# A change to a kernel

A Trainium2 kernel in Tile. Each change is traced through the code before it is run; then its result is given, and at the end why.

## The inputs

From the reference program:

~~~python
D_MODEL = 2048
BATCH = 1
SEQ = 512
DEPTH = 1
CHUNK = 64
Q_BLOCK = 128
SB_HEADS = 8
SB_HEAD_DIM = 128
SB_WIDTH = SB_HEADS * SB_HEAD_DIM
SGU_GROUPS = 8
SGU_GROUP_DIM = 128
SGU_WIDTH = SGU_GROUPS * SGU_GROUP_DIM
SGU_LEN = 128
D_FF = 4 * D_MODEL
IN_COLS = 3 * SB_WIDTH + 2 * SGU_WIDTH + 2 * D_MODEL
EPS = 1e-6
kernel_name = "hybrid_stickbreak_sgu_block"
_drawn_inputs = setup_inputs
def setup_inputs(seed: int = 0) -> dict:
    key = jax.random.key(seed)
    ks = jax.random.split(key, 16)
    f32 = jnp.float32
    nrm = lambda k, shape, s: jax.random.normal(k, shape, f32) * s
    return {
        "x": nrm(ks[0], (BATCH, SEQ, D_MODEL), 1.0),
        "g_mix": 1.0 + nrm(ks[1], (DEPTH, D_MODEL), 0.05),
        "w_in": nrm(ks[2], (DEPTH, D_MODEL, IN_COLS), D_MODEL ** -0.5),
        "g_q": 1.0 + nrm(ks[3], (DEPTH, SB_HEADS, SB_HEAD_DIM), 0.05),
        "g_k": 1.0 + nrm(ks[4], (DEPTH, SB_HEADS, SB_HEAD_DIM), 0.05),
        "sgu_ln_g": 1.0 + nrm(ks[5], (DEPTH, SGU_WIDTH), 0.05),
        "sgu_ln_b": nrm(ks[6], (DEPTH, SGU_WIDTH), 0.02),
        "w_spatial": nrm(ks[7], (DEPTH, SGU_GROUPS, SGU_LEN, SGU_LEN), SGU_LEN ** -0.5),
        "b_spatial": 1.0 + nrm(ks[8], (DEPTH, SGU_GROUPS, SGU_LEN), 0.05),
        "w_oa": nrm(ks[9], (DEPTH, SB_WIDTH, D_MODEL), SB_WIDTH ** -0.5),
        "w_ob": nrm(ks[10], (DEPTH, SGU_WIDTH, D_MODEL), SGU_WIDTH ** -0.5),
        "w_out": nrm(ks[11], (DEPTH, D_MODEL, D_MODEL), D_MODEL ** -0.5),
        "g_ff": 1.0 + nrm(ks[12], (DEPTH, D_MODEL), 0.05),
        "w_ff1": nrm(ks[13], (DEPTH, D_MODEL, D_FF), D_MODEL ** -0.5),
        "w_ff2": nrm(ks[14], (DEPTH, D_FF, D_MODEL), D_FF ** -0.5),
    }
def setup_inputs(seed=0):
    import zlib
    import numpy as np
    out = dict(_drawn_inputs(seed))
    spreads = {}
    factors = {'g_q': 7.947, 'g_k': 7.617, 'sgu_ln_g': 3.799, 'sgu_ln_b': 8.0, 'b_spatial': 3.626}
    for name, (base, spread) in spreads.items():
        noise = np.random.default_rng([zlib.crc32(name.encode()), seed]).standard_normal(out[name].shape)
        drawn = base * np.exp(spread * noise) if base else spread * noise
        out[name] = __import__('jax').numpy.asarray(drawn.astype(out[name].dtype))
    for name, factor in factors.items():
        out[name] = (out[name] * factor).astype(out[name].dtype)
    return out
~~~

## The kernel

This version passes the check below.

~~~python
from contextlib import ExitStack
import concourse.bass as bass
import concourse.tile as tile
from concourse import mybir
from concourse.masks import make_identity
from concourse._compat import with_exitstack
F32 = mybir.dt.float32
F32R = mybir.dt.float32r
AF = mybir.ActivationFunctionType
ALU = mybir.AluOpType
AX = mybir.AxisListType
P = 128
D = 2048
S = 512
NTB = S // P
KT = D // P
HEADS = 8
SBW = 1024
SGW = 1024
GROUPS = 8
DFF = 4 * D
EPS = 1e-6
CK = 2
W = 512
@with_exitstack
def tile_hybrid_layer(ctx: ExitStack, tc: tile.TileContext, x, g_mix, w_in, g_q, g_k, ln_g, ln_b,
                      w_sp, b_sp, w_oa, w_ob, w_out, g_ff, w_ff1, w_ff2, out):
    nc = tc.nc
    const = ctx.enter_context(tc.tile_pool(name="const", bufs=1))
    wpool = ctx.enter_context(tc.tile_pool(name="wpool", bufs=3))
    small = ctx.enter_context(tc.tile_pool(name="small", bufs=8))
    slots = ctx.enter_context(tc.tile_pool(name="slots", bufs=80))
    ps_acc = ctx.enter_context(tc.tile_pool(name="ps_acc", bufs=6, space=bass.MemoryType.PSUM))
    ps_aux = ctx.enter_context(tc.tile_pool(name="ps_aux", bufs=2, space=bass.MemoryType.PSUM))
    def slot(name, dt=F32):
        return slots.tile([P, 512], dt, name=name, tag="slot")
    def acc(name):
        return ps_acc.tile([P, 512], F32, name=name, tag="acc")
    def aux(name):
        return ps_aux.tile([P, 512], F32, name=name, tag="aux")
    def tiny(n, name):
        return small.tile([P, n], F32, name=name, tag=f"tiny{n}")
    def f32(ap):
        return ap.bitcast(F32)
    def mm3(o, lh, rh, start, stop):
        nc.tensor.matmul(o, lhsT=lh[0], rhs=rh[0], start=start, stop=False)
        nc.tensor.matmul(o, lhsT=lh[0], rhs=rh[1], start=False, stop=False)
        nc.tensor.matmul(o, lhsT=lh[1], rhs=rh[0], start=False, stop=stop)
    state = {"load": None}
    def weight(wap, kt, c0):
        raw = wpool.tile([P, CK, W], F32, name="w_raw", tag="w_raw")
        state["load"] = nc.sync.dma_start(
            out=raw, in_=wap[kt * P:(kt + CK) * P, c0:c0 + W].rearrange("(k p) c -> p k c", p=P))
        hi = wpool.tile([P, CK, W], F32R, name="w_hi", tag="w_hi")
        nc.scalar.copy(out=hi, in_=raw)
        lo = wpool.tile([P, CK, W], F32R, name="w_lo", tag="w_lo")
        nc.vector.tensor_tensor(out=lo, in0=raw, in1=f32(hi), op=ALU.subtract)
        return hi, lo
    def split(src, name, scale=None):
        hi, lo = slot(name + "_hi", F32R), slot(name + "_lo", F32R)
        split_to(hi, lo, src, scale)
        return hi, lo
    def split_to(hi, lo, src, scale=None):
        if scale is None:
            nc.scalar.copy(out=hi, in_=src)
            nc.vector.tensor_tensor(out=lo, in0=src, in1=f32(hi), op=ALU.subtract)
        else:
            nc.scalar.activation(out=hi, in_=src, func=AF.Copy, scale=scale)
            nc.vector.scalar_tensor_tensor(out=lo, in0=src, scalar=scale, in1=f32(hi),
                                           op0=ALU.mult, op1=ALU.subtract)
    def by_token(wap, c0, lhs, nk, evac, name):
        o = [acc(name) for _ in range(NTB)]
        for kt in range(0, nk, CK):
            hi, lo = weight(wap, kt, c0)
            for tb in range(NTB):
                for k in range(CK):
                    a = [part[:, tb * P:(tb + 1) * P] for part in lhs(kt + k)]
                    mm3(o[tb], a, (hi[:, k, :], lo[:, k, :]), kt + k == 0, kt + k == nk - 1)
        for tb in range(NTB):
            evac(tb, o[tb])
    def by_column(wap, c0, rhs, nk, evac, name):
        o = [acc(name) for _ in range(W // P)]
        for kt in range(0, nk, CK):
            hi, lo = weight(wap, kt, c0)
            for c in range(W // P):
                for k in range(CK):
                    a = [part[:, k, c * P:(c + 1) * P] for part in (hi, lo)]
                    mm3(o[c], a, rhs(kt + k), kt + k == 0, kt + k == nk - 1)
        for c in range(W // P):
            evac(c, o[c])
    ident = const.tile([P, P], F32, name="ident")
    make_identity(nc, ident)
    ones = const.tile([P, P], F32, name="ones")
    nc.gpsimd.memset(ones, 1.0)
    past = const.tile([P, P], F32, name="past")
    nc.gpsimd.memset(past, 1.0)
    nc.gpsimd.affine_select(out=past, in_=past, compare_op=ALU.is_gt, fill=0.0, base=0,
                            pattern=[[-1, P]], channel_multiplier=1)
    later = const.tile([P, S], F32, name="later")
    nc.gpsimd.memset(later, 0.0)
    nc.gpsimd.affine_select(out=later[:, S - P:], in_=later[:, S - P:], compare_op=ALU.is_gt,
                            fill=1.0, base=0, pattern=[[-1, P]], channel_multiplier=1)
    mhalf = const.tile([P, 4], F32, name="mhalf")
    nc.gpsimd.memset(mhalf, -0.5)
    def rsqrt(ms, n, name):
        r = tiny(n, name)
        nc.gpsimd.tensor_tensor(out=r, in0=ms, in1=mhalf[:, :n], op=ALU.pow)
        return r
    xq = {}
    def load_x(q):
        for tb in range(NTB):
            t = slot("xq")
            nc.sync.dma_start(out=t, in_=x[tb * P:(tb + 1) * P, q * 512:(q + 1) * 512])
            xq[tb, q] = t
    load_x(0)
    gains = const.tile([48, P], F32, name="gains")
    nc.sync.dma_start(out=gains[0:16, :], in_=g_mix.rearrange("o (k p) -> (o k) p", p=P))
    nc.sync.dma_start(out=gains[16:32, :], in_=g_ff.rearrange("o (k p) -> (o k) p", p=P))
    nc.sync.dma_start(out=gains[32:40, :], in_=g_q[0])
    nc.sync.dma_start(out=gains[40:48, :], in_=g_k[0])
    gp = aux("gp")
    nc.tensor.transpose(out=gp[:, :48], in_=gains, identity=ident[:48, :48])
    gT = const.tile([P, 48], F32, name="gT")
    nc.vector.tensor_copy(out=gT, in_=gp[:, :48])
    for q in range(1, 4):
        load_x(q)
    hT = []
    for kt in range(KT):
        t = aux("xT")
        for tb in range(NTB):
            c = (kt % 4) * P
            nc.tensor.transpose(out=t[:, tb * P:(tb + 1) * P], in_=xq[tb, kt // 4][:, c:c + P],
                                identity=ident)
        hT.append(split(t, "hT", gT[:, kt:kt + 1]))
    hT_of = lambda k: hT[k]
    ss = const.tile([P, NTB, 4], F32, name="ss")
    for q in range(4):
        for tb in range(NTB):
            sq = slot("sq")
            nc.scalar.activation(out=sq, in_=xq[tb, q], func=AF.Square,
                                 accum_out=ss[:, tb, q:q + 1])
    ms = tiny(4, "ms")
    nc.vector.tensor_reduce(out=ms, in_=ss, axis=AX.X, op=ALU.add)
    nc.vector.tensor_scalar(out=ms, in0=ms, scalar1=1.0 / D, scalar2=EPS, op0=ALU.mult, op1=ALU.add)
    rstd = const.tile([P, NTB], F32, name="rstd")
    nc.gpsimd.tensor_tensor(out=rstd, in0=ms, in1=mhalf, op=ALU.pow)
    rp = aux("rp")
    for tb in range(NTB):
        dg = slot("dg")
        nc.vector.tensor_scalar(out=dg[:, :P], in0=ident, scalar1=rstd[:, tb:tb + 1], scalar2=None,
                                op0=ALU.mult)
        nc.tensor.matmul(rp[:, tb * P:(tb + 1) * P], lhsT=ones, rhs=dg[:, :P], start=True, stop=True)
    rstd_b = const.tile([P, S], F32, name="rstd_b")
    nc.vector.tensor_copy(out=rstd_b, in_=rp)
    win = w_in[0]
    oT = []
    for half in range(2):
        def heads_of(c0, g0, name):
            n = []
            def evac(tb, o):
                raw = slot(name + "_raw")
                nc.scalar.activation(out=raw, in_=o, func=AF.Copy, scale=rstd[:, tb:tb + 1])
                sq = slot("sq")
                nc.gpsimd.tensor_tensor(out=sq, in0=raw, in1=raw, op=ALU.mult)
                m = tiny(4, "m")
                nc.vector.tensor_reduce(out=m, in_=sq.rearrange("p (h d) -> p h d", d=P), axis=AX.X,
                                        op=ALU.add)
                nc.vector.tensor_scalar(out=m, in0=m, scalar1=1.0 / P, scalar2=EPS, op0=ALU.mult,
                                        op1=ALU.add)
                r = rsqrt(m, 4, "r")
                nq = slot(name + "_n")
                nc.vector.tensor_tensor(out=nq.rearrange("p (h d) -> p h d", d=P),
                                        in0=raw.rearrange("p (h d) -> p h d", d=P),
                                        in1=r.unsqueeze(2).to_broadcast([P, 4, P]), op=ALU.mult)
                n.append(nq)
            by_token(win, c0 + half * W, hT_of, KT, evac, name)
            parts = []
            for h in range(4):
                t = aux(name + "T")
                for tb in range(NTB):
                    nc.tensor.transpose(out=t[:, tb * P:(tb + 1) * P], in_=n[tb][:, h * P:(h + 1) * P],
                                        identity=ident)
                g = g0 + half * 4 + h
                parts.append(split(t, name + "T", gT[:, g:g + 1]))
            return parts
        qT = heads_of(0, 32, "q")
        kT = heads_of(SBW, 40, "k")
        v = []
        by_token(win, 2 * SBW + half * W, hT_of, KT,
                 lambda tb, o, v=v: v.append(split(o, "v", rstd[:, tb:tb + 1])), "v")
        scale = float(P) ** -0.5
        for h in range(4):
            a = []
            for tb in range(NTB):
                n = (tb + 1) * P
                z = aux("z")
                mm3(z[:, :n], [q[:, tb * P:n] for q in qT[h]], [k[:, :n] for k in kT[h]], True, True)
                beta, keep = slot("beta"), slot("keep")
                nc.scalar.activation(out=beta[:, :n], in_=z[:, :n], func=AF.Sigmoid, scale=scale)
                nc.scalar.activation(out=keep[:, :n], in_=z[:, :n], func=AF.Sigmoid, scale=-scale)
                rest = small.tile([P, S + 1], F32, name="rest", tag="rest", bufs=2)
                nc.gpsimd.memset(rest[:, n:n + 1], 1.0)
                nc.vector.tensor_tensor_scan(out=rest[:, :n][:, ::-1], data0=keep[:, :n][:, ::-1],
                                             data1=later[:, S - n:][:, ::-1], initial=1.0,
                                             op0=ALU.mult, op1=ALU.max)
                nc.gpsimd.tensor_tensor(out=beta[:, n - P:n], in0=beta[:, n - P:n], in1=past,
                                        op=ALU.mult)
                at = slot("a")
                nc.vector.tensor_tensor(out=at[:, :n], in0=beta[:, :n], in1=rest[:, 1:n + 1],
                                        op=ALU.mult)
                a.append(at)
            aT = []
            for sb in range(NTB):
                t = aux("aT")
                for tb in range(sb, NTB):
                    nc.tensor.transpose(out=t[:, tb * P:(tb + 1) * P], in_=a[tb][:, sb * P:(sb + 1) * P],
                                        identity=ident)
                hi, lo = slot("aT_hi", F32R), slot("aT_lo", F32R)
                split_to(hi[:, sb * P:], lo[:, sb * P:], t[:, sb * P:])
                aT.append((hi, lo))
            o = aux("o")
            for sb in range(NTB):
                mm3(o[:, sb * P:], [p[:, h * P:(h + 1) * P] for p in v[sb]],
                    [p[:, sb * P:] for p in aT[sb]], sb == 0, sb == NTB - 1)
            oT.append(split(o, "oT"))
    def gate(c0, name):
        g = []
        def evac(c, o):
            s = slot(name)
            nc.vector.tensor_tensor(out=s, in0=o, in1=rstd_b, op=ALU.mult)
            nc.scalar.activation(out=s, in_=s, func=AF.Sigmoid)
            g.append(s)
        by_column(win, c0, hT_of, KT, evac, name)
        return g
    GA = 3 * SBW + 2 * SGW
    merged_a = []
    for j in range(D // W):
        g = gate(GA + j * W, "ga")
        def evac_a(c, o):
            m = slot("merged_a")
            nc.vector.tensor_tensor(out=m, in0=o, in1=g[c], op=ALU.mult)
            merged_a.append(m)
        by_column(w_oa[0], j * W, lambda k: oT[k], SBW // P, evac_a, "ya")
    vg = {}
    VS = 3 * SBW + SGW
    for half in range(2):
        def evac_v(tb, o):
            t = slot("vg")
            nc.scalar.activation(out=t, in_=o, func=AF.Gelu, scale=rstd[:, tb:tb + 1])
            vg[tb, half] = t
        by_token(win, VS + half * W, hT_of, KT, evac_v, "vg")
    ref = state["load"]
    lng, lnb = [], []
    with tc.issue_after(ref.ins):
        for half in range(2):
            for src, dst, nm in ((ln_g, lng, "lng"), (ln_b, lnb, "lnb")):
                t = slot(nm)
                nc.sync.dma_start(out=t, in_=src[:, half * W:(half + 1) * W].to_broadcast([P, W]))
                dst.append(t)
    vn = {}
    for tb in range(NTB):
        st = tiny(12, "st")
        for half in range(2):
            nc.vector.bn_stats(out=st[:, half * 6:half * 6 + 6], in_=vg[tb, half])
        mv = tiny(2, "mv")
        nc.vector.bn_aggr(out=mv, in_=st)
        ve = tiny(1, "ve")
        nc.vector.tensor_scalar(out=ve, in0=mv[:, 1:2], scalar1=EPS, scalar2=None, op0=ALU.add)
        r = rsqrt(ve, 1, "r")
        for half in range(2):
            t = vg[tb, half]
            y = slot("y")
            nc.vector.tensor_scalar(out=y, in0=t, scalar1=mv[:, 0:1], scalar2=r, op0=ALU.subtract,
                                    op1=ALU.mult)
            nc.gpsimd.tensor_tensor(out=y, in0=y, in1=lng[half], op=ALU.mult)
            nc.gpsimd.tensor_tensor(out=y, in0=y, in1=lnb[half], op=ALU.add)
            vn[tb, half] = split(y, "vn")
    u = []
    for half in range(2):
        def evac_u(c, o):
            t = slot("u")
            nc.vector.tensor_tensor(out=t, in0=o, in1=rstd_b, op=ALU.mult)
            nc.scalar.activation(out=t, in_=t, func=AF.Gelu)
            u.append(t)
        by_column(win, 3 * SBW + half * W, hT_of, KT, evac_u, "u")
    wsT = []
    with tc.issue_after(ref.ins):
        ws, bs = [], []
        for half in range(2):
            t = slot("ws")
            nc.sync.dma_start(out=t.rearrange("p (g j) -> p g j", g=4),
                              in_=w_sp[0, half * 4:half * 4 + 4].rearrange("g i j -> i g j"))
            ws.append(t)
            t = slot("bs")
            nc.sync.dma_start(out=t, in_=b_sp.rearrange("o g i -> o (g i)")[:, half * W:(half + 1) * W]
                              .to_broadcast([P, W]))
            bs.append(t)
    for half in range(2):
        t = aux("wsT")
        for g in range(4):
            nc.tensor.transpose(out=t[:, g * P:(g + 1) * P], in_=ws[half][:, g * P:(g + 1) * P],
                                identity=ident)
        m = slot("wsm")
        nc.vector.tensor_copy(out=m[:64, :], in_=t[:64, :])
        m3 = m.rearrange("p (g i) -> p g i", g=4)
        nc.vector.memset(m3[64:, :, :64], 0.0)
        nc.vector.tensor_copy(out=m3[64:, :, 64:], in_=t.rearrange("p (g i) -> p g i", g=4)[64:, :, 64:])
        wsT.append(split(m, "wsT"))
    sT = []
    for g in range(GROUPS):
        half, c = g // 4, (g % 4) * P
        o = aux("mix")
        for tb in range(NTB):
            mm3(o[:, tb * P:(tb + 1) * P], [p[:, c:c + P] for p in vn[tb, half]],
                [p[:, c:c + P] for p in wsT[half]], True, True)
        t = slot("smix")
        nc.vector.tensor_tensor(out=t.rearrange("p (b i) -> p b i", b=NTB),
                                in0=o.rearrange("p (b i) -> p b i", b=NTB),
                                in1=bs[half][:, c:c + P].unsqueeze(1).to_broadcast([P, NTB, P]),
                                op=ALU.add)
        nc.gpsimd.tensor_tensor(out=t, in0=t, in1=u[g], op=ALU.mult)
        sT.append(split(t, "sT"))
    mT = []
    for j in range(D // W):
        g = gate(GA + D + j * W, "gb")
        def evac_b(c, o):
            m = slot("merged")
            nc.vector.tensor_tensor(out=m, in0=o, in1=g[c], op=ALU.mult)
            nc.gpsimd.tensor_tensor(out=m, in0=m, in1=merged_a[j * 4 + c], op=ALU.add)
            mT.append(split(m, "mT"))
        by_column(w_ob[0], j * W, lambda k: sT[k], SGW // P, evac_b, "yb")
    x2 = {}
    h2T = []
    ss2 = const.tile([P, NTB, 4], F32, name="ss2")
    for j in range(D // W):
        def evac_x(tb, o):
            t = x2[tb, j]
            nc.vector.tensor_tensor(out=t, in0=o, in1=t, op=ALU.add)
            sq = slot("sq")
            nc.scalar.activation(out=sq, in_=t, func=AF.Square, accum_out=ss2[:, tb, j:j + 1])
        ref = state["load"]
        with tc.issue_after(ref.ins):
            for tb in range(NTB):
                t = slot("x2")
                nc.sync.dma_start(out=t, in_=x[tb * P:(tb + 1) * P, j * W:(j + 1) * W])
                x2[tb, j] = t
        by_token(w_out[0], j * W, lambda k: mT[k], KT, evac_x, "xo")
        for c in range(4):
            t = aux("x2T")
            for tb in range(NTB):
                nc.tensor.transpose(out=t[:, tb * P:(tb + 1) * P], in_=x2[tb, j][:, c * P:(c + 1) * P],
                                    identity=ident)
            k = 16 + j * 4 + c
            h2T.append(split(t, "h2T", gT[:, k:k + 1]))
    ms2 = tiny(4, "ms2")
    nc.vector.tensor_reduce(out=ms2, in_=ss2, axis=AX.X, op=ALU.add)
    nc.vector.tensor_scalar(out=ms2, in0=ms2, scalar1=1.0 / D, scalar2=EPS, op0=ALU.mult, op1=ALU.add)
    rr = const.tile([P, NTB], F32, name="rr")
    nc.vector.reciprocal(out=rr, in_=ms2)
    NF = 2
    for f in range(DFF // (NF * W)):
        act = []
        def evac_f(c, o):
            t = slot("relu")
            nc.scalar.activation(out=t, in_=o, func=AF.Relu)
            nc.vector.tensor_tensor(out=t, in0=t, in1=t, op=ALU.mult)
            act.append(split(t, "act"))
        for i in range(NF):
            by_column(w_ff1[0], (f * NF + i) * W, lambda k: h2T[k], KT, evac_f, "f1")
        for j in range(D // W):
            def evac_y(tb, o):
                t = x2[tb, j]
                nc.vector.scalar_tensor_tensor(out=t, in0=o, scalar=rr[:, tb:tb + 1], in1=t,
                                               op0=ALU.mult, op1=ALU.add)
                if f == DFF // (NF * W) - 1:
                    nc.sync.dma_start(out=out[tb * P:(tb + 1) * P, j * W:(j + 1) * W], in_=t)
            by_token(w_ff2[0][f * NF * W:(f + 1) * NF * W, :], j * W, lambda k: act[k], NF * W // P,
                     evac_y, "f2")
_INS = ["x", "g_mix", "w_in", "g_q", "g_k", "sgu_ln_g", "sgu_ln_b", "w_spatial", "b_spatial",
        "w_oa", "w_ob", "w_out", "g_ff", "w_ff1", "w_ff2"]
def kernel(**inputs):
    import numpy as np
    import concourse.bacc as bacc
    from concourse.bass_utils import run_bass_kernel_spmd as run
    nc = bacc.Bacc("TRN2", target_bir_lowering=False, num_devices=1)
    arrays, args = {}, {}
    for name in _INS:
        a = np.ascontiguousarray(inputs[name])
        arrays[f"in_{name}_dram"] = a
        args[name] = nc.dram_tensor(f"in_{name}_dram", a.shape, mybir.dt.from_np(a.dtype),
                                    kind="ExternalInput").ap()
    out = nc.dram_tensor("out_0_dram", (S, D), F32, kind="ExternalOutput").ap()
    args["x"] = args["x"][0]
    with tile.TileContext(nc) as tc:
        tile_hybrid_layer(tc, *[args[n] for n in _INS], out)
    r = run(nc, [arrays], core_ids=[0])
    return r.results[0]["out_0_dram"].reshape(1, S, D)
~~~

## The check

Each version is built for the chip and then run in the instruction-level simulator with its race detector on. The run must end, and the outputs must be finite and agree with the reference within bounds. A version can fail by a data race, a semaphore race, a deadlock, NaN or inf, wrong values, a read of memory that it has not written, or a refusal by the build. The simulator fills memory that was never written with NaN and refuses most reads of bytes that still belong to an earlier tile. Tile gives a tile its slot at its first write; tiles of one tag take their slots in the order in which the code first writes them, while other ready work may be reordered; a deadlock over slots is found when the kernel is built.

## Change 1, to the kernel above

~~~diff
--- before.py
+++ after.py
@@ -1,3 +1,4 @@
+import collections
 from contextlib import ExitStack
 import concourse.bass as bass
 import concourse.tile as tile
@@ -29,7 +30,7 @@
     const = ctx.enter_context(tc.tile_pool(name="const", bufs=1))
     wpool = ctx.enter_context(tc.tile_pool(name="wpool", bufs=3))
     small = ctx.enter_context(tc.tile_pool(name="small", bufs=8))
-    slots = ctx.enter_context(tc.tile_pool(name="slots", bufs=80))
+    slots = ctx.enter_context(tc.tile_pool(name="slots", bufs=76))
     ps_acc = ctx.enter_context(tc.tile_pool(name="ps_acc", bufs=6, space=bass.MemoryType.PSUM))
     ps_aux = ctx.enter_context(tc.tile_pool(name="ps_aux", bufs=2, space=bass.MemoryType.PSUM))
     def slot(name, dt=F32):
@@ -47,6 +48,13 @@
         nc.tensor.matmul(o, lhsT=lh[0], rhs=rh[1], start=False, stop=False)
         nc.tensor.matmul(o, lhsT=lh[1], rhs=rh[0], start=False, stop=stop)
     state = {"load": None}
+    behind = collections.deque()
+    def step():
+        if behind:
+            behind.popleft()()
+    def flush():
+        while behind:
+            step()
     def weight(wap, kt, c0):
         raw = wpool.tile([P, CK, W], F32, name="w_raw", tag="w_raw")
         state["load"] = nc.sync.dma_start(
@@ -76,6 +84,7 @@
                 for k in range(CK):
                     a = [part[:, tb * P:(tb + 1) * P] for part in lhs(kt + k)]
                     mm3(o[tb], a, (hi[:, k, :], lo[:, k, :]), kt + k == 0, kt + k == nk - 1)
+            step()
         for tb in range(NTB):
             evac(tb, o[tb])
     def by_column(wap, c0, rhs, nk, evac, name):
@@ -86,6 +95,7 @@
                 for k in range(CK):
                     a = [part[:, k, c * P:(c + 1) * P] for part in (hi, lo)]
                     mm3(o[c], a, rhs(kt + k), kt + k == 0, kt + k == nk - 1)
+            step()
         for c in range(W // P):
             evac(c, o[c])
     ident = const.tile([P, P], F32, name="ident")
@@ -122,107 +132,125 @@
     nc.tensor.transpose(out=gp[:, :48], in_=gains, identity=ident[:48, :48])
     gT = const.tile([P, 48], F32, name="gT")
     nc.vector.tensor_copy(out=gT, in_=gp[:, :48])
-    for q in range(1, 4):
-        load_x(q)
     hT = []
-    for kt in range(KT):
-        t = aux("xT")
+    def load_h(q):
+        for kt in range(4 * q, 4 * q + 4):
+            t = aux("xT")
+            for tb in range(NTB):
+                c = (kt % 4) * P
+                nc.tensor.transpose(out=t[:, tb * P:(tb + 1) * P], in_=xq[tb, q][:, c:c + P],
+                                    identity=ident)
+            hT.append(split(t, "hT", gT[:, kt:kt + 1]))
+    def hT_of(k):
+        if k == len(hT):
+            load_h(k // 4)
+        return hT[k]
+    ss = const.tile([P, NTB, 4], F32, name="ss")
+    rstd = const.tile([P, NTB], F32, name="rstd")
+    rstd_b = const.tile([P, S], F32, name="rstd_b")
+    def scale_of_x():
+        for q in range(4):
+            for tb in range(NTB):
+                sq = slot("sq")
+                nc.scalar.activation(out=sq, in_=xq[tb, q], func=AF.Square,
+                                     accum_out=ss[:, tb, q:q + 1])
+        ms = tiny(4, "ms")
+        nc.vector.tensor_reduce(out=ms, in_=ss, axis=AX.X, op=ALU.add)
+        nc.vector.tensor_scalar(out=ms, in0=ms, scalar1=1.0 / D, scalar2=EPS, op0=ALU.mult, op1=ALU.add)
+        nc.gpsimd.tensor_tensor(out=rstd, in0=ms, in1=mhalf, op=ALU.pow)
+        rp = aux("rp")
         for tb in range(NTB):
-            c = (kt % 4) * P
-            nc.tensor.transpose(out=t[:, tb * P:(tb + 1) * P], in_=xq[tb, kt // 4][:, c:c + P],
-                                identity=ident)
-        hT.append(split(t, "hT", gT[:, kt:kt + 1]))
-    hT_of = lambda k: hT[k]
-    ss = const.tile([P, NTB, 4], F32, name="ss")
-    for q in range(4):
-        for tb in range(NTB):
+            dg = slot("dg")
+            nc.vector.tensor_scalar(out=dg[:, :P], in0=ident, scalar1=rstd[:, tb:tb + 1], scalar2=None,
+                                    op0=ALU.mult)
+            nc.tensor.matmul(rp[:, tb * P:(tb + 1) * P], lhsT=ones, rhs=dg[:, :P], start=True, stop=True)
+        nc.vector.tensor_copy(out=rstd_b, in_=rp)
+    behind.extend([lambda: load_x(1), lambda: None, lambda: load_x(2), lambda: None,
+                   lambda: load_x(3), lambda: None, scale_of_x])
+    win = w_in[0]
+    oT = [None] * HEADS
+    scale = float(P) ** -0.5
+    def heads_of(c0, g0, half, name):
+        n, parts = [], []
+        def evac(tb, o):
+            raw = slot(name + "_raw")
+            nc.scalar.activation(out=raw, in_=o, func=AF.Copy, scale=rstd[:, tb:tb + 1])
             sq = slot("sq")
-            nc.scalar.activation(out=sq, in_=xq[tb, q], func=AF.Square,
-                                 accum_out=ss[:, tb, q:q + 1])
-    ms = tiny(4, "ms")
-    nc.vector.tensor_reduce(out=ms, in_=ss, axis=AX.X, op=ALU.add)
-    nc.vector.tensor_scalar(out=ms, in0=ms, scalar1=1.0 / D, scalar2=EPS, op0=ALU.mult, op1=ALU.add)
-    rstd = const.tile([P, NTB], F32, name="rstd")
-    nc.gpsimd.tensor_tensor(out=rstd, in0=ms, in1=mhalf, op=ALU.pow)
-    rp = aux("rp")
-    for tb in range(NTB):
-        dg = slot("dg")
-        nc.vector.tensor_scalar(out=dg[:, :P], in0=ident, scalar1=rstd[:, tb:tb + 1], scalar2=None,
-                                op0=ALU.mult)
-        nc.tensor.matmul(rp[:, tb * P:(tb + 1) * P], lhsT=ones, rhs=dg[:, :P], start=True, stop=True)
-    rstd_b = const.tile([P, S], F32, name="rstd_b")
-    nc.vector.tensor_copy(out=rstd_b, in_=rp)
-    win = w_in[0]
-    oT = []
-    for half in range(2):
-        def heads_of(c0, g0, name):
-            n = []
-            def evac(tb, o):
-                raw = slot(name + "_raw")
-                nc.scalar.activation(out=raw, in_=o, func=AF.Copy, scale=rstd[:, tb:tb + 1])
-                sq = slot("sq")
-                nc.gpsimd.tensor_tensor(out=sq, in0=raw, in1=raw, op=ALU.mult)
-                m = tiny(4, "m")
-                nc.vector.tensor_reduce(out=m, in_=sq.rearrange("p (h d) -> p h d", d=P), axis=AX.X,
-                                        op=ALU.add)
-                nc.vector.tensor_scalar(out=m, in0=m, scalar1=1.0 / P, scalar2=EPS, op0=ALU.mult,
-                                        op1=ALU.add)
-                r = rsqrt(m, 4, "r")
-                nq = slot(name + "_n")
-                nc.vector.tensor_tensor(out=nq.rearrange("p (h d) -> p h d", d=P),
-                                        in0=raw.rearrange("p (h d) -> p h d", d=P),
-                                        in1=r.unsqueeze(2).to_broadcast([P, 4, P]), op=ALU.mult)
-                n.append(nq)
-            by_token(win, c0 + half * W, hT_of, KT, evac, name)
-            parts = []
-            for h in range(4):
-                t = aux(name + "T")
-                for tb in range(NTB):
-                    nc.tensor.transpose(out=t[:, tb * P:(tb + 1) * P], in_=n[tb][:, h * P:(h + 1) * P],
-                                        identity=ident)
-                g = g0 + half * 4 + h
-                parts.append(split(t, name + "T", gT[:, g:g + 1]))
-            return parts
-        qT = heads_of(0, 32, "q")
-        kT = heads_of(SBW, 40, "k")
-        v = []
-        by_token(win, 2 * SBW + half * W, hT_of, KT,
-                 lambda tb, o, v=v: v.append(split(o, "v", rstd[:, tb:tb + 1])), "v")
-        scale = float(P) ** -0.5
-        for h in range(4):
-            a = []
-            for tb in range(NTB):
+            nc.gpsimd.tensor_tensor(out=sq, in0=raw, in1=raw, op=ALU.mult)
+            m = tiny(4, "m")
+            nc.vector.tensor_reduce(out=m, in_=sq.rearrange("p (h d) -> p h d", d=P), axis=AX.X,
+                                    op=ALU.add)
+            nc.vector.tensor_scalar(out=m, in0=m, scalar1=1.0 / P, scalar2=EPS, op0=ALU.mult,
+                                    op1=ALU.add)
+            r = rsqrt(m, 4, "r")
+            raw3 = raw.rearrange("p (h d) -> p h d", d=P)
+            nc.vector.tensor_tensor(out=raw3, in0=raw3, in1=r.unsqueeze(2).to_broadcast([P, 4, P]),
+                                    op=ALU.mult)
+            n.append(raw)
+        by_token(win, c0 + half * W, hT_of, KT, evac, name)
+        def head(h):
+            t = aux(name + "T")
+            for tb in range(NTB):
+                nc.tensor.transpose(out=t[:, tb * P:(tb + 1) * P], in_=n[tb][:, h * P:(h + 1) * P],
+                                    identity=ident)
+            g = g0 + half * 4 + h
+            parts.append(split(t, name + "T", gT[:, g:g + 1]))
+        behind.extend([lambda h=h: head(h) for h in range(4)])
+        return parts
+    def attention(half, qT, kT, v):
+        a, aT = {}, {}
+        def weights(h):
+            room = {0: ("a", 384), 1: ("b", 0), 2: ("a", 0), 3: ("c", 0)}
+            beta = {k: slot("beta") for k in "abc"}
+            for tb in (3, 2, 1, 0):
                 n = (tb + 1) * P
+                key, c = room[tb]
                 z = aux("z")
                 mm3(z[:, :n], [q[:, tb * P:n] for q in qT[h]], [k[:, :n] for k in kT[h]], True, True)
-                beta, keep = slot("beta"), slot("keep")
-                nc.scalar.activation(out=beta[:, :n], in_=z[:, :n], func=AF.Sigmoid, scale=scale)
+                b = beta[key][:, c:c + n]
+                keep = slot("keep")
                 nc.scalar.activation(out=keep[:, :n], in_=z[:, :n], func=AF.Sigmoid, scale=-scale)
+                nc.scalar.activation(out=b, in_=z[:, :n], func=AF.Sigmoid, scale=scale)
                 rest = small.tile([P, S + 1], F32, name="rest", tag="rest", bufs=2)
                 nc.gpsimd.memset(rest[:, n:n + 1], 1.0)
                 nc.vector.tensor_tensor_scan(out=rest[:, :n][:, ::-1], data0=keep[:, :n][:, ::-1],
                                              data1=later[:, S - n:][:, ::-1], initial=1.0,
                                              op0=ALU.mult, op1=ALU.max)
-                nc.gpsimd.tensor_tensor(out=beta[:, n - P:n], in0=beta[:, n - P:n], in1=past,
-                                        op=ALU.mult)
-                at = slot("a")
-                nc.vector.tensor_tensor(out=at[:, :n], in0=beta[:, :n], in1=rest[:, 1:n + 1],
-                                        op=ALU.mult)
-                a.append(at)
-            aT = []
+                nc.gpsimd.tensor_tensor(out=b[:, n - P:], in0=b[:, n - P:], in1=past, op=ALU.mult)
+                nc.vector.tensor_tensor(out=b, in0=b, in1=rest[:, 1:n + 1], op=ALU.mult)
+                a[h, tb] = b
+        def turn(h):
+            hi = {k: slot("aT_hi", F32R) for k in "abc"}
+            lo = {k: slot("aT_lo", F32R) for k in "abc"}
             for sb in range(NTB):
                 t = aux("aT")
                 for tb in range(sb, NTB):
-                    nc.tensor.transpose(out=t[:, tb * P:(tb + 1) * P], in_=a[tb][:, sb * P:(sb + 1) * P],
-                                        identity=ident)
-                hi, lo = slot("aT_hi", F32R), slot("aT_lo", F32R)
-                split_to(hi[:, sb * P:], lo[:, sb * P:], t[:, sb * P:])
-                aT.append((hi, lo))
+                    nc.tensor.transpose(out=t[:, tb * P:(tb + 1) * P],
+                                        in_=a[h, tb][:, sb * P:(sb + 1) * P], identity=ident)
+                key, c = {0: ("a", 0), 1: ("b", 0), 2: ("c", 0), 3: ("b", 384)}[sb]
+                n = S - sb * P
+                parts = hi[key][:, c:c + n], lo[key][:, c:c + n]
+                split_to(*parts, t[:, sb * P:])
+                aT[h, sb] = parts
+        def product(h):
             o = aux("o")
             for sb in range(NTB):
-                mm3(o[:, sb * P:], [p[:, h * P:(h + 1) * P] for p in v[sb]],
-                    [p[:, sb * P:] for p in aT[sb]], sb == 0, sb == NTB - 1)
-            oT.append(split(o, "oT"))
+                mm3(o[:, sb * P:], [p[:, h * P:(h + 1) * P] for p in v[sb]], aT[h, sb],
+                    sb == 0, sb == NTB - 1)
+            oT[half * 4 + h] = split(o, "oT")
+        steps = []
+        for h in range(4):
+            steps.append([lambda h=h: weights(h)])
+            steps.append(([lambda h=h: product(h - 1)] if h else []) + [lambda h=h: turn(h)])
+        steps.append([lambda: product(3)])
+        return [lambda fs=fs: [f() for f in fs] for fs in steps]
+    for half in range(2):
+        qT = heads_of(0, 32, half, "q")
+        kT = heads_of(SBW, 40, half, "k")
+        v = []
+        by_token(win, 2 * SBW + half * W, hT_of, KT,
+                 lambda tb, o, v=v: v.append(split(o, "v", rstd[:, tb:tb + 1])), "v")
+        behind.extend(attention(half, qT, kT, v))
     def gate(c0, name):
         g = []
         def evac(c, o):
@@ -234,8 +262,10 @@
         return g
     GA = 3 * SBW + 2 * SGW
     merged_a = []
+    ga = [gate(GA, "ga"), gate(GA + W, "ga")]
+    flush()
     for j in range(D // W):
-        g = gate(GA + j * W, "ga")
+        g = ga[j] if j < 2 else gate(GA + j * W, "ga")
         def evac_a(c, o):
             m = slot("merged_a")
             nc.vector.tensor_tensor(out=m, in0=o, in1=g[c], op=ALU.mult)
@@ -258,7 +288,7 @@
                 nc.sync.dma_start(out=t, in_=src[:, half * W:(half + 1) * W].to_broadcast([P, W]))
                 dst.append(t)
     vn = {}
-    for tb in range(NTB):
+    def normed(tb):
         st = tiny(12, "st")
         for half in range(2):
             nc.vector.bn_stats(out=st[:, half * 6:half * 6 + 6], in_=vg[tb, half])
@@ -275,6 +305,7 @@
             nc.gpsimd.tensor_tensor(out=y, in0=y, in1=lng[half], op=ALU.mult)
             nc.gpsimd.tensor_tensor(out=y, in0=y, in1=lnb[half], op=ALU.add)
             vn[tb, half] = split(y, "vn")
+    behind.extend([lambda tb=tb: normed(tb) for tb in range(NTB)])
     u = []
     for half in range(2):
         def evac_u(c, o):
@@ -295,7 +326,7 @@
             nc.sync.dma_start(out=t, in_=b_sp.rearrange("o g i -> o (g i)")[:, half * W:(half + 1) * W]
                               .to_broadcast([P, W]))
             bs.append(t)
-    for half in range(2):
+    def spatial(half):
         t = aux("wsT")
         for g in range(4):
             nc.tensor.transpose(out=t[:, g * P:(g + 1) * P], in_=ws[half][:, g * P:(g + 1) * P],
@@ -304,10 +335,11 @@
         nc.vector.tensor_copy(out=m[:64, :], in_=t[:64, :])
         m3 = m.rearrange("p (g i) -> p g i", g=4)
         nc.vector.memset(m3[64:, :, :64], 0.0)
-        nc.vector.tensor_copy(out=m3[64:, :, 64:], in_=t.rearrange("p (g i) -> p g i", g=4)[64:, :, 64:])
+        nc.vector.tensor_copy(out=m3[64:, :, 64:],
+                              in_=t.rearrange("p (g i) -> p g i", g=4)[64:, :, 64:])
         wsT.append(split(m, "wsT"))
     sT = []
-    for g in range(GROUPS):
+    def mixed(g):
         half, c = g // 4, (g % 4) * P
         o = aux("mix")
         for tb in range(NTB):
@@ -320,9 +352,14 @@
                                 op=ALU.add)
         nc.gpsimd.tensor_tensor(out=t, in0=t, in1=u[g], op=ALU.mult)
         sT.append(split(t, "sT"))
+    flush()
+    spatial(0)
+    spatial(1)
+    behind.extend([lambda g=g: mixed(g) for g in range(GROUPS)])
     mT = []
     for j in range(D // W):
         g = gate(GA + D + j * W, "gb")
+        flush()
         def evac_b(c, o):
             m = slot("merged")
             nc.vector.tensor_tensor(out=m, in0=o, in1=g[c], op=ALU.mult)
@@ -345,13 +382,14 @@
                 nc.sync.dma_start(out=t, in_=x[tb * P:(tb + 1) * P, j * W:(j + 1) * W])
                 x2[tb, j] = t
         by_token(w_out[0], j * W, lambda k: mT[k], KT, evac_x, "xo")
-        for c in range(4):
+        def turned(c, j=j):
             t = aux("x2T")
             for tb in range(NTB):
                 nc.tensor.transpose(out=t[:, tb * P:(tb + 1) * P], in_=x2[tb, j][:, c * P:(c + 1) * P],
                                     identity=ident)
             k = 16 + j * 4 + c
             h2T.append(split(t, "h2T", gT[:, k:k + 1]))
+        behind.extend([lambda c=c, turned=turned: turned(c) for c in range(4)])
     ms2 = tiny(4, "ms2")
     nc.vector.tensor_reduce(out=ms2, in_=ss2, axis=AX.X, op=ALU.add)
     nc.vector.tensor_scalar(out=ms2, in0=ms2, scalar1=1.0 / D, scalar2=EPS, op0=ALU.mult, op1=ALU.add)
@@ -391,7 +429,7 @@
                                     kind="ExternalInput").ap()
     out = nc.dram_tensor("out_0_dram", (S, D), F32, kind="ExternalOutput").ap()
     args["x"] = args["x"][0]
-    with tile.TileContext(nc) as tc:
+    with tile.TileContext(nc, schedule_with_timeline_sim=True) as tc:
         tile_hybrid_layer(tc, *[args[n] for n in _INS], out)
     r = run(nc, [arrays], core_ids=[0])
     return r.results[0]["out_0_dram"].reshape(1, S, D)
~~~

### Trace

1. Hunks, in order.
- Import of `collections`.
- `slots` goes from `bufs=80` to `bufs=76` (one tag, "slot", 2 KiB per partition each).
- `behind`, `step`, `flush`: a queue of deferred code, popped once per weight trip in `by_token` and `by_column`.
- x loads, transposes to `hT`, `ss`/`rstd`/`rstd_b` become lazy or deferred.
- `heads_of` normalises `raw` in place, and its transposes are deferred.
- Attention is split into `weights`, `turn`, `product`; three tiles hold the triangles.
- Two `ga` gates are computed ahead of a `flush()`.
- `normed`, `spatial`, `mixed`, `turned` become functions, mostly deferred.
- `schedule_with_timeline_sim=True`.

2. Does `hT_of` read `xq` before it is loaded? The first `by_token` has nk=16, CK=2, so 8 trips. Trip 0: `k == len(hT)` at 0 calls `load_h(0)`, using the tiles of `load_x(0)`. The step after trip 0 is `load_x(1)`. Trip 2 (k=4) calls `load_h(1)`. The step after trip 2 is `load_x(2)`, and trip 4 (k=8) uses it. The step after trip 4 is `load_x(3)`, and trip 6 (k=12) uses it. The step after trip 6 is `scale_of_x`, which writes `rstd` before the q `evac` reads it. Later calls have k below 16, the final length. Sound.

3. Are deferred heads complete before attention indexes them? The four q heads run in trips 0-3 of k, the k heads in trips 0-3 of v. `attention` queues 9 steps. For half 0, eight run in the next q pass and `product(3)` at the first k trip, before the new q heads, since the deque is first-in first-out. For half 1, eight run in `gate(GA)`, the ninth in `gate(GA + W)`, then `flush()`. `half`, `qT`, `kT`, `v` are function arguments, so rebinding in the loop does not reach them. `oT` is indexed and full before `ya`.

4. Are the packed triangles disjoint and written before being read? `weights`: tb 3 in c 0:512, tb 2 in a 0:384, tb 1 in b 0:256, tb 0 in a 384:512. `turn`: sb 0 in a 0:512, sb 1 in b 0:384, sb 2 in c 0:256, sb 3 in b 384:512. Widths 512, 384, 256, 128 match `o[:, sb * P:]`. Columns outside these are never read. In `product`, the sb=0 matmul covers all 512 columns with `start`, then the others add, and the group is alone in its bank. No fault.

5. Do the in-place operations on `raw3` and `b` shift elements? Input and output APs are identical, so each element maps to itself. The Trainium skill's page on the Vector engine warns of partial overlap, which is absent here.

6. Slots, early phases. `hT` takes 16 pairs, 32 slots; 16 `xq` tiles make 48, plus one transient. Half 1 before attention: `hT` 32, `oT` 8, q 8, k 8, v 8 = 64. `weights(0)` adds 3 beta and one keep: 68, then head 0's q and k parts (4) and the keep go: 63. `turn(0)` adds 6: 69, then 66. `weights(1)` reaches 70. Later heads stay lower. All within 76.

7. Slots, gates and `ya`. After `product(3)`: 32 + 16 `oT` + 4 `ga` = 52; the second gate gives 56. At j=3: 32 + 16 + 12 `merged_a` + 4 gate + 1 = 65. Then `oT` is dead: `hT` 32 + `merged_a` 16 = 48. `vg` 8 and `lng`/`lnb` 4 make 60. `normed` adds one net per half-tile, peak about 69, leaving 32 + 16 + `vn` 16 = 64. `u` adds 8: 72.

8. The `ws` and `bs` loads take 4 more: exactly 76. Does `spatial(0)` then fit? Its transposes free `ws[0]`, and `m` takes that slot: 76. The split needs `wsT_hi` and `wsT_lo` while `m` is still read by the subtract. In code order `hi` is the 77th. Can other ready work free a slot? `spatial(1)`'s transposes need no slot and can take the second aux bank, which frees `ws[1]`: 75, and `hi` makes 76. `lo` then needs a 77th.

9. The 76 holders at that moment: `hT` 32 (read by every `gb` gate), `merged_a` 16 (read in `evac_b`), `vn` 16 and `u` 8 and `bs` 2 (read in `mixed`), `m` 1, `hi` 1. Does any release not depend on `lo`? `mixed(0)` matmuls take both parts of `wsT[0]`, so they need `lo`; `u` and `bs` go only after their outputs `t`, first written after `lo` in the tag. The `gb` matmuls may start in the acc banks, but `hT` is freed only by gate j=3, and gates 0-2 must first evacuate into slot tiles, again after `lo`. `m` is freed only by `lo`'s subtract. The cycle closes on itself.

10. Check against the passing constant 80. There `lo` is at most the 78th and the second split reaches 79. The naive sum in `mixed` at g=1 gives 81, over 80: 32 + 16 + 16 + 7 + 2 + 4 + 2 = 79, `t` in for `u[1]` out, then `hi` 80, `lo` 81. It resolves by run-ahead: with the g=0 and g=1 banks evacuated, the two aux banks take the `mix` matmuls of g=2 and g=3, which ends the reads of eight `vn` tiles and one `wsT` pair. So 80 does suffice there, while the run-ahead available at step 8 gives back only `ws[1]`.

11. A second place with the same pressure: `gb` j=2. `hT` 32 + `sT` 16 + `merged_a` 8 + `mT` 16 + gate 4 = 76, and `evac_b` needs `m` while `g[0]` is still its input. Gate j=3 cannot finish ahead: `yb` holds four of the six acc banks and it needs four. That is again a 77th.

12. Remaining places. `turned` for j uses `j=j` and its own bound function; `h2T` entries of the last j stay queued after the `w_out` loop, but the first `by_column` on `w_ff1` pops four steps in trips 0-3 and reads `h2T[12]` only at trip 6. `x2[tb, j]` is modified in `evac_y` only later in code. `mixed` has eight steps in the eight trips of gate `gb` 0, before `yb`. The effect of `schedule_with_timeline_sim` on ordering is not printed, but the tag's first-write order is fixed whatever it does.

13. Weighing: values, closures and ranges hold. The reduced pool cannot hold `wsT_lo` of `spatial(0)`, and nothing schedulable releases a slot. The forecast is a slot deadlock, found when the kernel is built.

Verdict before the run: it deadlocks (chance of passing: 5 in 100).

### Result

The version deadlocked.

~~~text
DeadlockException: Deadlock detected!
Tile wsT_lo_5590 (needed by I-5592, InstTensorTensor from kernel.py::74) is waiting for a slot of tag 'slot' of pool 'slots' (bufs=76); all of that tag's slots are held by bs_5574, bs_5578, hT_hi_125, hT_hi_134, hT_hi_143, hT_hi_152, hT_hi_229, hT_hi_238, hT_hi_247, hT_hi_256, hT_hi_333, hT_hi_342, hT_hi_351, hT_hi_360, hT_hi_437, hT_hi_446, hT_hi_455, hT_hi_464, hT_lo_126, hT_lo_135, hT_lo_144, hT_lo_153, hT_lo_230, hT_lo_239, hT_lo_248, hT_lo_257, hT_lo_334, hT_lo_343, hT_lo_352, hT_lo_361, hT_lo_438, hT_lo_447, hT_lo_456, hT_lo_465, merged_a_3532, merged_a_3534, merged_a_3536, merged_a_3538 [cut]
Tile mix_5690 (needed by I-5691, InstMatmult from kernel.py::47) is waiting for a slot of tag 'aux' of pool 'ps_aux' (bufs=2); all of that tag's slots are held by mix_5640, wsT_5593.
Tile w_hi_6118 (needed by I-6119, InstTensorCopy from kernel.py::63) is waiting for a slot of tag 'w_hi' (without tag= or offset=, a tile's tag is its name) of pool 'wpool' (bufs=3); all of that tag's slots are held by w_hi_6028, w_hi_6058, w_hi_6088.
Tile w_raw_6238 (needed by I-6239, InstDMACopy from kernel.py::60) is waiting for a slot of tag 'w_raw' (without tag= or offset=, a tile's tag is its name) of pool 'wpool' (bufs=3); all of that tag's slots are held by w_raw_6116, w_raw_6178, w_raw_6208.
If the tiles on a line above must be live at the same time, raise bufs= for their tag or give some of them another tag.
  line 432, in kernel: with tile.TileContext(nc, schedule_with_timeline_sim=True) as tc:
~~~

## Trying a fix

Steps 8 and 9 found it: `wsT_lo_5590`, the low part that `spatial(0)` splits, is the 77th tile under `bufs=76`, and aux tile `wsT_5593` is the run-ahead of `spatial(1)`. Pool size is the fault; 80 also covers step 11's 77th.

~~~diff
--- before.py
+++ after.py
@@ -31,5 +31,5 @@
     wpool = ctx.enter_context(tc.tile_pool(name="wpool", bufs=3))
     small = ctx.enter_context(tc.tile_pool(name="small", bufs=8))
-    slots = ctx.enter_context(tc.tile_pool(name="slots", bufs=76))
+    slots = ctx.enter_context(tc.tile_pool(name="slots", bufs=80))
     ps_acc = ctx.enter_context(tc.tile_pool(name="ps_acc", bufs=6, space=bass.MemoryType.PSUM))
     ps_aux = ctx.enter_context(tc.tile_pool(name="ps_aux", bufs=2, space=bass.MemoryType.PSUM))
~~~

The second split now peaks at 79 and `mixed(0)` at 80; 79 slots would stop there. `mixed(1)` fills slot 80 with its sum, then needs the matmuls of groups 2 and 3 to run ahead and release eight `vn` tiles and a `wsT` pair. `gb` at j=2 needs 77. Space equals the passing version's, as no pool grew. The risk left is that run-ahead under the new scheduler, or a fault the deadlock hid; both look small. Chance of passing: 89 in 100.

The patched version passed the check.

The run confirms that 80 slots carry the pool through `spatial(0)`, `mixed` and `gb` at j=2; no smaller size above 76 was run, and nothing was run on a chip. The patch is a real cure: it adds no ordering. It gives up the smaller pool and keeps the deferred steps, the packed triangles and the in-place writes. No printed place is left to mend.

## Why change 1 failed

The rule that decides the case, its first half stated in the check: a tag's tiles are first written in code order, and a slot returns only after its tile's last access, read or write. So when every slot is held, a holder helps only if its remaining readers can run without the waiting tile and without any tile of the tag first written after it. Before the change the pool of 80 protected these lines: the low part of the first `wsT` split was at most the 78th tile.

On a chip. The build stops while the instructions are being ordered, so no program exists and nothing reaches a chip.

The trace in hindsight. The forecast was right, and by the real cause. Steps 8 and 9 decided it.

Step 3 is false in part: "The four q heads run in trips 0-3 of k" holds for half 0 only. In half 1 `product(3)` takes trip 0 and the q heads take trips 1-4. Nothing depends on it.

Step 11's second place recounts rightly, but the build stopped before any run could test it at 76. The patched version does not have it, since 77 fits in 80. It also passed the pressure of step 10, where `mixed` at g=1 needs the run-ahead of g=2 and g=3.

Step 12 left the effect of `schedule_with_timeline_sim` open. The message shows that `wsT_lo_5590` found no slot with it on, and the patched version passed with it on.

To carry over. When a change lowers `bufs` of a tag that many phases share, list the live tiles at each phase's fullest first write, then ask which holder can be released without the tile being written or a later tile of that same tag.
